# A change to a kernel

A Trainium2 kernel in raw Bass. Each change is traced through the code before it is run; then its result is given, and at the end why.

## The inputs

From the reference program:

~~~python
D_MODEL = 1024
BATCH = 1
SEQ = 256
DEPTH = 2
N_MIXERS = 4
N_PER_MIXER = tuple((DEPTH - m + N_MIXERS - 1) // N_MIXERS for m in range(N_MIXERS))
PLE_DIM = 256
ROPE_THETA = 10000.0
EPS = 1e-6
Q_BLOCK = 128
D_FF = (-((-8 * D_MODEL) // 3) + 255) // 256 * 256
GLA_HEADS = 4
GLA_DK = D_MODEL // 2
GLA_DV = D_MODEL
GLA_HK = GLA_DK // GLA_HEADS
GLA_HV = GLA_DV // GLA_HEADS
GLA_RANK = 16
GLA_TAU = 16.0
GLA_CHUNK = 64
GLA_IN = 2 * GLA_DK + 2 * GLA_DV + 2 * GLA_RANK
DIFF_HEAD_DIM = 64
DIFF_HEADS = D_MODEL // (2 * DIFF_HEAD_DIM)
DIFF_IN = 3 * D_MODEL
SSD_D_INNER = 2 * D_MODEL
SSD_HEAD_DIM = 64
SSD_HEADS = SSD_D_INNER // SSD_HEAD_DIM
SSD_GROUPS = 8
SSD_STATE = 128
SSD_CONV = 5
SSD_CHUNK = 128
SSD_CONV_DIM = SSD_D_INNER + 2 * SSD_GROUPS * SSD_STATE
SSD_IN = SSD_D_INNER + SSD_CONV_DIM + 2 * SSD_HEADS
DIL_PAIRS = ((128, 1), (512, 4), (2048, 16))
DIL_GROUPS = len(DIL_PAIRS)
DIL_HEADS = 16
DIL_HEAD_DIM = 64
DIL_WIDTH = DIL_HEADS * DIL_HEAD_DIM
def setup_inputs(seed=0):
    out = dict(first_inputs(seed))
    for name, value in second_inputs(seed + 1).items():
        if name != "x":
            out[name + "_2"] = value
    return out
def setup_inputs(seed=0):
    import zlib
    import numpy as np
    out = dict(_drawn_inputs(seed))
    spreads = {}
    factors = {'ple_norm': 4.369,
     'gla_b_gate_f': 8.0,
     'gla_b_gate_b': 8.0,
     'diff_lam_q1': 4.683,
     'diff_lam_k1': 6.922,
     'diff_lam_q2': 3.745,
     'diff_lam_k2': 6.36,
     'norm_g_2': 4.069,
     'q_norm_g_2': 8.0,
     'k_norm_g_2': 8.0}
    for name, (base, spread) in spreads.items():
        noise = np.random.default_rng([zlib.crc32(name.encode()), seed]).standard_normal(out[name].shape)
        drawn = base * np.exp(spread * noise) if base else spread * noise
        out[name] = jnp.asarray(drawn.astype(out[name].dtype))
    for name, factor in factors.items():
        out[name] = (out[name] * factor).astype(out[name].dtype)
    return out
~~~

## The kernel

This version passes the check below. Parts that the changes do not touch are left out, as marked.

~~~python
import math
from contextlib import ExitStack
import numpy as np
import concourse.bass as bass
from concourse import mybir
from concourse.alu_op_type import AluOpType as ALU
F32 = mybir.dt.float32
F32R = mybir.dt.float32r
U32 = mybir.dt.uint32
ACT = mybir.ActivationFunctionType
AXX = mybir.AxisListType.X
P = 128
SEQ, D = 256, 1024
TT = SEQ // P
KT = D // P
NW = 512
EPS = 1e-6
FF = (-((-8 * D) // 3) + 255) // 256 * 256
FKT = FF // P
FT = FF // 256
PLE = 256
HALF = D // 2
GLA_H, GLA_HK, GLA_HV, GLA_C, GLA_R = 4, 128, 256, 64, 16
GLA_K = GLA_H * GLA_HK
DF_H, DF_HD = 8, 64
LAMBDA_INIT = 0.8 - 0.6 * math.exp(-0.3)
MB_H, MB_HD = 16, 64
# ... lines 28 to 35 stand in the diff
TILES += [IN] * 6 + OUT + LAYER
DF_OUT = DF_IN + 6
FFN_IN1 = DF_OUT + 4
FFN_OUT1 = FFN_IN1 + FT
PLE1 = FFN_OUT1 + 2
CV_IN = PLE1 + 4
TILES += [IN] * 8 + [IN] * 2
CV_OUT = CV_IN + 8
MB_IN = CV_OUT + 2
TILES += [IN] * 8 + OUT
MB_OUT = MB_IN + 8
END = [0]
# ... lines 48 to 60 stand in the diff
    for _step, _at in (("scores", _u), ("soft", _u + 1), ("aT", _u + 2)):
        _steps.setdefault(_at, []).append((_step, _h))
for _n, _u in enumerate(((6, 5, 6, 8, 9), (8, 10, 12, 13, 14), (13, 15, 16, 17, 18), (18, 17, 18, 19, 20))):
    for _step, _at in zip((("sums", _n), ("rope", _n), ("add", _n), ("qkT", 2 * _n), ("qkT", 2 * _n + 1)), _u):
# ... lines 65 to 82 left out
C_NORM, C_GLA, C_DF, C_QG, C_KG, C_CONV, N_COLS = 0, 64, 66, 67, 68, 69, 69 + KT * CONV_K
K_ID, K_TRI, K_MASK, K_COS, K_SIN, K_DIST, N_CONST = 0, 128, 384, 640, 768, 896, 896 + 384
R_GQ, R_GK, R_LAM, N_ROWS = 0, 128, 256, 512
T_BANKS = (4, 5, 6, 7)
class Count:
    def __init__(self, sem):
        self.sem, self.value, self.turn, self.rate = sem, {}, None, {}
    def up(self, name, by=1):
        self.value[name] = self.value.get(name, 0) + by
        return self.value[name]
    def wait(self, eng, name, value):
        if self.turn is not None:
            eng.wait_ge(self.sem(name), self.turn * self.rate[name] + value)
        elif value > 0:
            eng.wait_ge(self.sem(name), value)
    def enter(self, turn, rate):
        self.turn, self.rate, self.before = turn, rate, dict(self.value)
    def leave(self, turns):
        for name, value in self.value.items():
# ... lines 102 to 105 left out
def build(nc, stream, x, p, cols_d, rows_d, consts_d, wgate_d, out):
    ctx = ExitStack()
    with ctx:
        def sb(name, shape, dt=F32, scope=ctx):
            return scope.enter_context(nc.sbuf_tensor(name, shape, dt))
        sems = {}
        def sem(name):
            if name not in sems:
                sems[name] = ctx.enter_context(nc.semaphore(name))
            return sems[name]
        bank = [ctx.enter_context(nc.psum_tensor(f"bank{b}", [P, NW], F32)) for b in range(8)]
        raw = sb("raw", [P, RAW, 2 * NW])
# ... lines 118 to 120 left out
        X = (sb("x_hi", [P, KT, SEQ], F32R), sb("x_lo", [P, KT, SEQ], F32R))
        Y = (sb("y_hi", [P, KT, SEQ], F32R), sb("y_lo", [P, KT, SEQ], F32R))
        PT = (sb("p_hi", [P, 2, SEQ], F32R), sb("p_lo", [P, 2, SEQ], F32R))
        p_tok = sb("p_tok", [P, 2, TT, PLE])
        cols = sb("cols", [P, N_COLS])
        consts = sb("consts", [P, N_CONST])
        rows = sb("rows", [P, N_ROWS])
        junk = sb("junk", [P, NW])
# ... lines 129 to 132 left out
        rstd_q = sb("rstd_q", [P, TT])
        ident = consts[:, K_ID:K_ID + P]
# ... lines 135 to 137 left out
        qk_tok = sb("gla_qk_tok", [P, 2, TT, GLA_K], scope=s)
        la = sb("gla_log_a", [P, TT, 2 * GLA_K], scope=s)
        qkT = sb("gla_qkT", [P, 2, GLA_H * SEQ], scope=s)
        qE = sb("gla_qE", [P, 2, GLA_H * SEQ], scope=s)
        kE = sb("gla_kE", [P, 2, GLA_H * SEQ], scope=s)
        gv = sb("gla_v", [P, TT, D], scope=s)
        gr = sb("gla_r", [P, TT, D], scope=s)
        gtmp = sb("gla_tmp", [P, 4, NW], scope=s)
        wg = sb("gla_wgate", [33, 2 * GLA_K], scope=s)
        zt = sb("gla_z_tok", [P, TT, 2 * GLA_R], scope=s)
        zT = sb("gla_zT", [33, SEQ], scope=s)
        decay = sb("gla_decay", [P, 2, GLA_H * 4], scope=s)
        oss = sb("gla_oss", [P, 3, TT * GLA_H], scope=s)
        s.close()
        kD = qk_tok[:, :, :, :].rearrange("p a t n -> p a (t n)")
        kDt = la[:, :, :].rearrange("p t n -> p (t n)").rearrange("p (d t n) -> p d t n", d=2, t=TT)
        probs = qkT[:, 0, :].rearrange("p (t n) -> p t n", t=TT)
        st_even = kE[:, :, :].rearrange("p a n -> p (a n)").rearrange("p (s n) -> p s n", n=GLA_HV)
        st_odd = gtmp[:, :, :].rearrange("p a n -> p (a n)").rearrange("p (s n) -> p s n", n=GLA_HV)
        states = (st_even, st_odd)
        grown = gtmp[:, :, :].rearrange("p (e a) n -> p e (a n)", e=2)
# ... lines 159 to 199 left out
        mo = sb("mb_o", [P, TT, D], scope=s)
        ms2 = sb("mb_s", [P, 2, 3 * P], scope=s)
# ... lines 202 to 217 stand in the diff
            with sp.Fori(1, UNITS // RAW) as i:
                for u in range(RAW):
                    sp.wait_ge(sem("w_lo"), i * RAW + (u - RAW + 1))
                    sp.dma_start(raw[:, u, :], stream[i * RAW + u]).then_inc(sem(f"raw{u}"), 16)
            for n in range(UNITS // RAW * RAW, UNITS):
                sp.wait_ge(sem("w_lo"), n - RAW + 1)
                sp.dma_start(raw[:, n % RAW, :], stream[n]).then_inc(sem(f"raw{n % RAW}"), 16)
            for half in range(2):
                sp.wait_ge(sem("h_new"), 28 + 2 * (half + 1))
                sp.dma_start(out.rearrange("(t p) d -> p t d", p=P)[:, :, half * HALF:(half + 1) * HALF],
                             h[:, :, half * HALF:(half + 1) * HALF]).then_inc(sem("out_done"), 16)
            sp.wait_ge(sem("out_done"), 32)
        @block.gpsimd
        def _(pool):
# ... lines 232 to 235 left out
            def power(src, mean, dst, n, scale, eps=EPS):
                step(nc.gpsimd.tensor_scalar(mean, src, scale, eps, ALU.mult, ALU.add))
                return nc.gpsimd.tensor_tensor(dst, mean, neg_half[:, 0:n], ALU.pow)
            def row_norm(j):
# ... lines 240 to 242 left out
                c.wait(pool, "pool_step", c.up("pool_step"))
                power(ms[:, j, 0, :], ms[:, j, 1, :], rstd[:, j, :], TT, 1.0 / D).then_inc(sem("rstd"), 1)
            nc.gpsimd.memset(neg_half[:, :], -0.5).then_inc(sem("pool_step"), 1)
            c.wait(pool, "pool_step", c.up("pool_step"))
            row_norm(0)
# ... lines 248 to 255 stand in the diff
                pool.wait_ge(sem("df_ss"), TT * (m + 1))
                dst, by = (dqr[:, m // 3, :], DF_HD ** 0.5) if m in (0, 3) else (dss[:, 2, :], 1.0)
                power(dss[:, 0, :], dss[:, 1, :], dst, TT * 8, by * by / DF_HD, by * by * EPS)\
                    .then_inc(sem("df_rstd"), 1)
            def df_cos(m):
                for k in range(TT):
                    xt = dtok[:, m % 2, k, :].rearrange("p (a e) -> p a e", a=4)
                    pool.wait_ge(sem("df_swap"), TT * m + k + 1)
                    nc.gpsimd.tensor_tensor(xt, xt, rot[:, (0, 1, 1, 0)[m], 0, k, :].unsqueeze(1).to_broadcast([P, 4, P]),
                                            ALU.mult).then_inc(sem("df_cos"), 1)
# ... lines 266 to 288 left out
            for t in range(4):
                pool.wait_ge(sem("mb_ss"), TT * (t + 1))
                power(mss[:, 0, :], mss[:, 1, :], mss[:, 2, :], TT * 8, 1.0 / MB_HD).then_inc(sem("mb_rstd"), 1)
        @block.scalar
        def _(act):
            c = Count(sem)
            pos = [0]
            A = nc.scalar.activation
            def split_to(end):
                for u in range(pos[0], min(end, UNITS)):
# ... lines 299 to 311 stand in the diff
                    last.then_inc(sem("lhs_hi"), 1)
            def norm_gain(j):
                return lambda kt: cols[:, C_NORM + j * KT + kt:C_NORM + j * KT + kt + 1]
            def mixer_lhs(j, dst, out):
                split_to(END[out + 4] - 1 + AHEAD + 1)
                lhs_hi(dst, norm_gain(j), (4, 5))
                squares(j, 0)
                split_to(END[out + 4] + 1 + AHEAD)
                lhs_hi(dst, norm_gain(j), (6, 7))
                squares(j, 1)
            def squares(j, half):
                if j:
                    act.wait_ge(sem("h_new"), 4 * (j - 1) + 2 * (half + 1))
                for t in range(TT):
                    c.wait(act, "stats", c.value.get("stats", 0))
                    A(junk[:, :], h[:, t, half * HALF:(half + 1) * HALF], ACT.Square,
                      accum_out=stats[:, j, half, t:t + 1]).then_inc(sem("stats"), 1)
                    c.up("stats")
            def next_lhs(j, dst, tile):
                first = tile + 1
                split_to(END[first] + 2 + AHEAD)
                lhs_hi(dst, norm_gain(j), (4, 5))
                squares(j, 0)
                split_to(END[first + 1] + 1 + AHEAD)
                lhs_hi(dst, norm_gain(j), (6, 7))
                squares(j, 1)
            def evacuate(tile, j, dst, width, signal, func=ACT.Copy, scale=None):
                split_to(END[tile + 1] + AHEAD)
                act.wait_ge(sem("rstd"), j + 1)
                c.wait(act, "w_used", END[tile + 1])
# ... lines 342 to 399 stand in the diff
                    for k in range(TT):
                        A(sg[:, (t - tin) % 2, k, :], bank[2 * (t % 2) + k][:, 0:256], ACT.Silu,
                          scale=rstd[:, j, k:k + 1]).then_inc(sem("ffn_silu"), 1)
                        c.up("ffn_silu")
# ... lines 404 to 576 left out
        def _(dve):
            c = Count(sem)
            pos = [0]
            V = nc.vector
# ... lines 581 to 594 stand in the diff
                            .then_inc(sem("lhs"), 1)
                        continue
                    for k in range(2):
                        last = V.scalar_tensor_tensor(dst[1][:, kt + k, :], bank[b][:, k * SEQ:(k + 1) * SEQ],
# ... lines 599 to 601 left out
            def norm_gain(j):
                return lambda kt: cols[:, C_NORM + j * KT + kt:C_NORM + j * KT + kt + 1]
            def residual(tile, half):
                split_to(END[tile + 1] + AHEAD - 2)
                c.wait(dve, "w_used", END[tile + 1])
                for t in range(TT):
                    V.tensor_tensor(h[:, t, half * HALF:(half + 1) * HALF], h[:, t, half * HALF:(half + 1) * HALF],
                                    bank[2 * (tile % 2) + t][:, :], ALU.add).then_inc(sem("h_new"), 1)
            def mixer_out(tile, j, dst):
                residual(tile, 0)
                split_to(END[tile + 1] + 2 + AHEAD)
                lhs_lo(dst, norm_gain(j), (4, 5))
                residual(tile + 1, 1)
                split_to(END[tile + 2] + 1 + AHEAD)
                lhs_lo(dst, norm_gain(j), (6, 7))
            def parts_out(out, j, dst):
                residual(out + 2, 0)
                split_to(END[out + 4] - 1 + AHEAD)
                lhs_lo(dst, norm_gain(j), (4, 5))
# ... lines 621 to 640 stand in the diff
                edge = GLA_C - 1 if d == 0 else 0
                V.tensor_copy(decay[:, d, :], grown[:, 0, :].rearrange("p (a i) -> p a i", i=GLA_C)[:, :, edge])\
                    .then_inc(sem("gla_gated"), 1)
                dve.wait_ge(sem("gla_gated"), 4 * d + 3)
                V.tensor_tensor(kD[:, d, :].rearrange("p (a i) -> p a i", i=GLA_C),
# ... lines 646 to 698 stand in the diff
                def product(t):
                    split_to(END[t + 1] + AHEAD)
                    for k in range(TT):
                        c.wait(dve, "ffn_silu", c.up("ffn_silu"))
                        V.scalar_tensor_tensor(mid[:, (t - tin) % 2, k, :], bank[2 * (t % 2) + k][:, 256:512],
                                               rstd[:, j, k:k + 1], sg[:, (t - tin) % 2, k, :],
                                               ALU.mult, ALU.mult).then_inc(sem("ffn_mid"), 1)
                def parts(t, kt, at):
# ... lines 707 to 749 left out
                                        gated[:, k, :], ALU.add).then_inc(sem("h_new"), 1)
# ... lines 751 to 972 left out
        def _(pe):
# ... lines 974 to 976 left out
            def claim(b):
                if b in free:
                    c.wait(pe, *free[b])
            def product(tile, lhs, signal, kt0=0, need=None, hooks=(), width=NW, by=1, beside=None, part=None):
# ... lines 981 to 983 left out
                for k in range(n):
# ... lines 985 to 996 left out
                    for t in range(TT):
                        for kk in range(each):
                            kt = kt0 + 2 * k + kk
                            for i, (a, w) in enumerate(((0, whi), (0, wlo), (1, whi))):
                                last = T.matmul(bank[pair + t][:, 0:width],
                                                lhs[a][:, kt, t * P:(t + 1) * P],
                                                w[:, u % RING, kk * width:(kk + 1) * width],
                                                start=part != 1 and k == kk == i == 0,
                                                stop=part != 0 and k == n - 1 and kk == each - 1 and i == 2)
                    last.then_inc(sem("w_used"), 1)
# ... lines 1007 to 1019 stand in the diff
                    free[b] = ("lhs", c.up("lhs"))
                    need.append(free[b])
                return need
            def h_T(half, version):
                pe.wait_ge(sem("h_new"), 4 * (version - 1) + 2 * (half + 1))
                return lhs_T(h, (4, 5) if half == 0 else (6, 7))
            def parts(tile, lhs, need, beside, version=None):
                got = []
                for part in range(2):
                    for t in range(2):
                        hooks = [(1, lambda: got.extend(h_T(0, version)))] if version and part == t == 1 else ()
                        product(tile + 2 * part + t, lhs, "h_new" if part else None, kt0=4 * part, part=part,
                                need=need if t == 0 else None, beside=beside, hooks=hooks)
                return got
            def chained(tile, lhs, signal, version, need=None, hooks=()):
                got = []
# ... lines 1036 to 1044 stand in the diff
                for t in range(TT):
                    last = T.transpose(bank[4][0:32, t * P:(t + 1) * P], zt[:, t, :], ident)
                last.then_inc(sem("gla_zT_filled"), 1)
                free[4] = ("gla_zT", 1)
            def pre_gates():
                pe.wait_ge(sem("gla_zT"), 1)
                pe.wait_ge(sem("gla_ones"), 1)
                pe.wait_ge(sem("wg_in"), 16)
                for g in range(4):
                    claim(T_BANKS[g])
                    T.matmul(bank[T_BANKS[g]][:, :], zT[0:33, (g % 2) * P:(g % 2 + 1) * P],
                             wg[0:33, (g // 2) * GLA_K:(g // 2 + 1) * GLA_K], start=True, stop=True)\
                        .then_inc(sem("gla_pre"), 1)
                    free[T_BANKS[g]] = ("gla_la", g + 1)
            def qk_T():
                pe.wait_ge(sem("gla_in"), 6)
                for g in range(4):
                    claim(T_BANKS[g])
                    for k in range(2):
                        for t in range(TT):
                            hd = 2 * (g % 2) + k
                            last = T.transpose(bank[T_BANKS[g]][:, k * SEQ + t * P:k * SEQ + (t + 1) * P],
# ... lines 1067 to 1076 stand in the diff
                            hd = 2 * (g % 2) + k
                            last = T.matmul(bank[T_BANKS[g]][:, k * SEQ + t * P:k * SEQ + (t + 1) * P],
                                            la[:, t, d * GLA_K + hd * P:d * GLA_K + (hd + 1) * P],
# ... lines 1080 to 1098 stand in the diff
                        last = T.matmul(bank[T_BANKS[g]][:, hd * P:(hd + 1) * P], kE[:, d, at], qE[:, d, at],
# ... lines 1100 to 1132 stand in the diff
                             if (ch > 0 if d == 0 else ch < 3)]
                    for n, (ch, d) in enumerate(inter):
                        r = (ch % 2) * GLA_C
                        last = T.matmul(bank[b][r:r + GLA_C, at],
# ... lines 1137 to 1164 stand in the diff
                def mid_T(t):
                    b = T_BANKS[(t - tin) % 2]
                    c.wait(pe, "ffn_mid", TT * (t - tin + 1) + TT * FT * n)
# ... lines 1168 to 1371 left out
def _units(w, tiles):
    k = w.shape[0]
    return np.concatenate([w[:, t].reshape(k // 256, 2, P, NW).transpose(0, 2, 1, 3).reshape(k // 256, P, 2 * NW)
                           for t in tiles])
def _plain(n):
    return [slice(t, t + NW) for t in range(0, n, NW)]
def _ordered(width, *tiles):
    return [slice(t * width, (t + 1) * width) for t in tiles]
def _parts(w):
    return np.concatenate([_units(w[k:k + HALF], _plain(D)) for k in (0, HALF)])
# ... lines 1382 to 1385 left out
def _constants():
    i = np.arange(P)
    same = (i[:, None] // GLA_C) == (i[None, :] // GLA_C)
    up = same & (i[:, None] <= i[None, :])
    down = same & (i[:, None] >= i[None, :])
    strict = same & (i[:, None] > i[None, :])
    half = DF_HD // 2
# ... lines 1393 to 1401 left out
def kernel(**inputs):
# ... lines 1403 to 1405 left out
    gla = a["gla_w_in"][0]
    z = gla[:, 3 * D:3 * D + 2 * GLA_R].reshape(KT, P, 2 * GLA_R).transpose(1, 0, 2).reshape(P, -1)
    first = np.zeros((1, P, 2 * NW), np.float32)
    first[0, :, :z.shape[1]] = z
    def layer(n):
        gate, proj = _units(a["ple_w_gate"][n], _plain(D)), _units(a["ple_w_proj"][n], _plain(D))
# ... lines 1412 to 1418 stand in the diff
    norms = [a["norm_mix"][0], a["norm_ffn"][0], a["ple_norm"][0], a["norm_mix"][1], a["norm_ffn"][1],
             a["ple_norm"][1], a["norm_g_2"][0], a["norm_g_2"][1]]
    cols = np.concatenate(
# ... lines 1422 to 1439 left out
~~~

## The check

Each version is built for the chip and then run in the instruction-level simulator with its race detector on. The run must end, and the outputs must be finite and agree with the reference within bounds. A version can fail by a data race, a semaphore race, a deadlock, NaN or inf, wrong values, a read of memory that it has not written, or a refusal by the build. The simulator fills memory that was never written with NaN and refuses most reads of bytes that still belong to an earlier tile.

## Change 1, to the kernel above

~~~diff
--- before.py
+++ after.py
@@ -28,8 +28,8 @@
 CONV_K = 3
 IN, OUT = KT // 2, [KT // 4] * 4
 LAYER = [IN] * FT + [FKT // 2] * 2 + [IN, 1] * 2
-TILES = [1] + [IN] * 6 + [IN] * 2 + LAYER
-GLA_IN, GLA_OUT, FFN_IN0 = 0, 7, 9
+TILES = [1] + [IN] * 6 + OUT + LAYER
+GLA_IN, GLA_OUT, FFN_IN0 = 0, 7, 11
 FFN_OUT0 = FFN_IN0 + FT
 PLE0 = FFN_OUT0 + 2
 DF_IN = PLE0 + 4
@@ -48,13 +48,20 @@
 for _n in TILES:
     END.append(END[-1] + _n)
 UNITS = END[-1]
+Z_COLS = 2 * GLA_R * KT
 RAW, RING = 4, 8
 AHEAD = 6
-def plan(first, tiles, steps):
+def plan(first, tiles, steps, ends_first=False):
     base = END[first]
     found = [(base + u, 1, n, step, arg) for u, row in steps.items() for n, (step, arg) in enumerate(row)]
-    found += [(END[first + t + 1], 2, 0, "tile", t) for t in range(tiles)]
+    found += [(END[first + t + 1], 0 if ends_first else 2, 0, "tile", t) for t in range(tiles)]
     return [(u, step, arg) for u, _, _, step, arg in sorted(found, key=lambda x: x[:3])]
+GLA_PLAN = plan(GLA_IN, 7, {
+    3: [("zT", 0)], 4: [("gates", 0)], 6: [("expabs", 0)], 7: [("ln", 0)], 10: [("qkT", 0)],
+    11: [("cumulate", 0)], 12: [("cumulate", 1)], 14: [("kDT", 0)], 15: [("kDT", 1), ("scores", 0)],
+    16: [("scores", 1)], 17: [("states", 0)], 19: [("states", 1), ("out", 0)], 20: [("y", 0)],
+    21: [("out", 1)], 22: [("states", 2), ("y", 1)], 23: [("states", 3)], 24: [("half", 0), ("out", 2)],
+    25: [("out", 3)], 26: [("y", 2), ("y", 3)], 28: [("half", 1)]}, ends_first=True)
 _steps = {1: [("second", 0)], 21: [("av", _h) for _h in range(4)] + [("osq", 0)], 25: [("av", 4), ("av", 5)],
           26: [("av", 6), ("av", 7), ("osq", 1)], 23: [("norm", 0)], 24: [("half", 0)]}
 for _h, _u in enumerate((14, 15, 17, 18, 20, 21, 22, 23)):
@@ -202,16 +209,25 @@
         mp = sb("mb_p", [P, 4, 3 * P], scope=s)
         mpT = sb("mb_pT", [P, 3, 3 * P], scope=s)
         s.close()
+        O_BANK = (4, 4, 4, 7)
+        GLA_Y_BANKS = (((5, 6), 0), ((7, 4), 4))
+        def gla_gain(kt):
+            return cols[:, C_GLA + kt % 2:C_GLA + kt % 2 + 1]
         block = ctx.enter_context(nc.Block())
         def layer(n):
             return (FFN_IN0, FFN_OUT0, PLE0) if n == 0 else (FFN_IN1, FFN_OUT1, PLE1)
         @block.sync
         def _(sp):
-            sp.dma_start(h[:, :, :], x.rearrange("(t p) d -> p t d", p=P)).then_inc(sem("x_in"), 16)
-            sp.dma_start(consts[:, :], consts_d).then_inc(sem("consts_in"), 16)
-            sp.dma_start(cols[:, :], cols_d).then_inc(sem("cols_in"), 16)
-            for u in range(RAW):
+            sp.dma_start(ident, consts_d[:, K_ID:K_ID + P]).then_inc(sem("ident_in"), 16)
+            for half in range(2):
+                at = slice(half * HALF, (half + 1) * HALF)
+                sp.dma_start(h[:, :, at], x.rearrange("(t p) d -> p t d", p=P)[:, :, at]).then_inc(sem(f"x_in{half}"), 16)
+                if half == 0:
+                    sp.dma_start(cols[:, :], cols_d).then_inc(sem("cols_in"), 16)
+                    sp.dma_start(raw[:, 0, 0:Z_COLS], stream[0][:, 0:Z_COLS]).then_inc(sem("raw0"), 16)
+            for u in range(1, RAW):
                 sp.dma_start(raw[:, u, :], stream[u]).then_inc(sem(f"raw{u}"), 16)
+            sp.dma_start(consts[:, P:], consts_d[:, P:]).then_inc(sem("consts_in"), 16)
             sp.dma_start(wg[:, :], wgate_d).then_inc(sem("wg_in"), 16)
             sp.dma_start(p_tok[:, :, :, :], p.rearrange("l (t p) d -> p l t d", p=P)).then_inc(sem("p_in"), 16)
             sp.dma_start(rows[:, :], rows_d.to_broadcast([P, N_ROWS])).then_inc(sem("rows_in"), 16)
@@ -248,8 +264,11 @@
             pool.wait_ge(sem("rstd"), 1)
             nc.gpsimd.tensor_scalar(rstd_q[:, :], rstd[:, 0, :], GLA_HK ** -0.5, None, ALU.mult)\
                 .then_inc(sem("rstd_q"), 1)
-            pool.wait_ge(sem("gla_sq"), TT * GLA_H)
-            power(oss[:, 0, :], oss[:, 1, :], oss[:, 2, :], TT * GLA_H, 1.0 / GLA_HV).then_inc(sem("gla_rstd"), 1)
+            for hd in range(GLA_H):
+                pool.wait_ge(sem("gla_sq"), TT * (hd + 1))
+                both = slice(hd, TT * GLA_H, GLA_H)
+                power(oss[:, 0, both], oss[:, 1, both], oss[:, 2, both], TT, 1.0 / GLA_HV)\
+                    .then_inc(sem("gla_rstd"), 1)
             for j in (1, 2, 3):
                 row_norm(j)
             def df_power(m):
@@ -299,13 +318,14 @@
                     c.wait(act, f"raw{u % RAW}", 16 * (u // RAW + 1))
                     if u >= RING:
                         c.wait(act, "w_used", u - RING + 1)
-                    w = 256 if u == 0 else 2 * NW
+                    w = Z_COLS if u == 0 else 2 * NW
                     A(whi[:, u % RING, 0:w], raw[:, u % RAW, 0:w], ACT.Copy).then_inc(sem("w_hi"), 1)
                 pos[0] = max(pos[0], min(end, UNITS))
-            def lhs_hi(dst, gain, banks):
-                for b in banks:
+            def lhs_hi(dst, gain, banks, kt0=None):
+                kt0 = 2 * (banks[0] - T_BANKS[0]) if kt0 is None else kt0
+                for n, b in enumerate(banks):
                     c.wait(act, "lhs_filled", c.up("lhs_filled"))
-                    kt = 2 * (b - T_BANKS[0])
+                    kt = kt0 + 2 * n
                     for k in range(2):
                         scale = 1.0 if gain is None else gain(kt + k)
                         last = A(dst[0][:, kt + k, :], bank[b][:, k * SEQ:(k + 1) * SEQ], ACT.Copy, scale=scale)
@@ -342,58 +362,76 @@
                 for t in range(TT):
                     A(dst(t), bank[2 * (tile % 2) + t][:, 0:width], func,
                       scale=(scale if scale is not None else rstd[:, j, :])[:, t:t + 1]).then_inc(sem(signal), 1)
+            split_to(1)
             act.wait_ge(sem("cols_in"), 16)
-            act.wait_ge(sem("x_in"), 16)
-            lhs_hi(X, norm_gain(0), (4, 5, 6, 7))
+            lhs_hi(X, norm_gain(0), (4, 5))
+            split_to(2)
+            lhs_hi(X, norm_gain(0), (6, 7))
+            split_to(3)
+            act.wait_ge(sem("x_in0"), 16)
+            act.wait_ge(sem("x_in1"), 16)
             squares(0, 0)
+            split_to(4)
             squares(0, 1)
-            evacuate(GLA_IN, 0, lambda t: zt[:, t, :], 2 * GLA_R, "gla_in")
-            act.wait_ge(sem("rstd_q"), 1)
-            evacuate(GLA_IN + 1, 0, lambda t: qk_tok[:, 0, t, :], NW, "gla_in", scale=rstd_q)
-            evacuate(GLA_IN + 2, 0, lambda t: qk_tok[:, 1, t, :], NW, "gla_in")
-            for g in range(4):
-                act.wait_ge(sem("gla_pre"), g + 1)
-                A(gtmp[:, g, :], bank[T_BANKS[g]][:, :], ACT.Abs).then_inc(sem("gla_abs"), 1)
-            for g in range(4):
-                act.wait_ge(sem("gla_abs"), g + 1)
-                A(gtmp[:, g, :], gtmp[:, g, :], ACT.Exp, scale=-1.0).then_inc(sem("gla_expabs"), 1)
-            for g in range(4):
-                act.wait_ge(sem("gla_expabs"), g + 1)
-                A(gtmp[:, g, :], gtmp[:, g, :], ACT.Ln, bias=1.0).then_inc(sem("gla_ln"), 1)
-            evacuate(GLA_IN + 3, 0, lambda t: gv[:, t, 0:NW], NW, "gla_in")
-            for g in range(4):
-                act.wait_ge(sem("gla_qkT_filled"), g + 1)
-                A(qkT[:, g // 2, (g % 2) * NW:(g % 2 + 1) * NW], bank[T_BANKS[g]][:, :], ACT.Copy)\
-                    .then_inc(sem("gla_qkT"), 1)
-            evacuate(GLA_IN + 4, 0, lambda t: gv[:, t, NW:2 * NW], NW, "gla_in")
-            for g in range(4):
-                act.wait_ge(sem("gla_cum"), g + 1)
-                if g == 2:
-                    act.wait_ge(sem("gla_gated"), 4)
-                for e, sign in enumerate((1.0, -1.0)):
-                    A(grown[:, e, (g % 2) * NW:(g % 2 + 1) * NW], bank[T_BANKS[g]][:, :], ACT.Exp, scale=sign)\
-                        .then_inc(sem("gla_exp"), 1)
-            evacuate(GLA_IN + 5, 0, lambda t: gr[:, t, 0:NW], NW, "gla_in", func=ACT.Silu)
-            for g in range(4):
-                act.wait_ge(sem("gla_kDt_filled"), g + 1)
-                A(kDt[:, g // 2, g % 2, :], bank[T_BANKS[g]][:, :], ACT.Copy).then_inc(sem("gla_kDt"), 1)
-            evacuate(GLA_IN + 6, 0, lambda t: gr[:, t, NW:2 * NW], NW, "gla_in", func=ACT.Silu)
-            for g in range(4):
-                act.wait_ge(sem("gla_head"), 2 * (g // 2) + 2)
-                for k in range(2):
-                    c.wait(act, "gla_sq", c.value.get("gla_sq", 0))
-                    hd = 2 * (g // 2) + k
-                    A(junk[:, 0:GLA_HV], bank[2 * (g % 2) + g // 2][:, k * GLA_HV:(k + 1) * GLA_HV], ACT.Square,
-                      accum_out=oss[:, 0, (g % 2) * GLA_H + hd:(g % 2) * GLA_H + hd + 1]).then_inc(sem("gla_sq"), 1)
-                    c.up("gla_sq")
-            lhs_hi(Y, lambda kt: cols[:, C_GLA + kt % 2:C_GLA + kt % 2 + 1], T_BANKS)
+            def gla_tile(t):
+                half = slice((t - 3) // 2 * NW, ((t - 3) // 2 + 1) * NW)
+                if t == 0:
+                    evacuate(GLA_IN, 0, lambda k: zt[:, k, :], 2 * GLA_R, "gla_in")
+                elif t <= 2:
+                    act.wait_ge(sem("rstd_q"), 1)
+                    evacuate(GLA_IN + t, 0, lambda k: qk_tok[:, t - 1, k, :], NW, "gla_in",
+                             scale=rstd_q if t == 1 else None)
+                elif t % 2 == 1:
+                    evacuate(GLA_IN + t, 0, lambda k: gv[:, k, half], NW, "gla_in")
+                else:
+                    evacuate(GLA_IN + t, 0, lambda k: gr[:, k, half], NW, "gla_in", func=ACT.Silu)
+            for u, step, arg in GLA_PLAN:
+                split_to(u + AHEAD + 1)
+                if step == "tile":
+                    gla_tile(arg)
+                elif step == "gates":
+                    for g in range(4):
+                        act.wait_ge(sem("gla_pre"), g + 1)
+                        A(gtmp[:, g, :], bank[T_BANKS[g]][:, :], ACT.Abs).then_inc(sem("gla_abs"), 1)
+                elif step == "expabs":
+                    for g in range(4):
+                        act.wait_ge(sem("gla_abs"), g + 1)
+                        A(gtmp[:, g, :], gtmp[:, g, :], ACT.Exp, scale=-1.0).then_inc(sem("gla_expabs"), 1)
+                elif step == "ln":
+                    for g in range(4):
+                        act.wait_ge(sem("gla_expabs"), g + 1)
+                        A(gtmp[:, g, :], gtmp[:, g, :], ACT.Ln, bias=1.0).then_inc(sem("gla_ln"), 1)
+                elif step == "qkT":
+                    for g in range(4):
+                        act.wait_ge(sem("gla_qkT_filled"), g + 1)
+                        A(qkT[:, g // 2, (g % 2) * NW:(g % 2 + 1) * NW], bank[T_BANKS[g]][:, :], ACT.Copy)\
+                            .then_inc(sem("gla_qkT"), 1)
+                elif step == "cumulate":
+                    for g in (2 * arg, 2 * arg + 1):
+                        act.wait_ge(sem("gla_cum"), g + 1)
+                        act.wait_ge(sem("gla_la"), 4)
+                        if arg:
+                            act.wait_ge(sem("gla_gated"), 4)
+                        for e, sign in enumerate((1.0, -1.0)):
+                            A(grown[:, e, (g % 2) * NW:(g % 2 + 1) * NW], bank[T_BANKS[g]][:, :], ACT.Exp, scale=sign)\
+                                .then_inc(sem("gla_exp"), 1)
+                elif step == "kDT":
+                    for g in (2 * arg, 2 * arg + 1):
+                        act.wait_ge(sem("gla_kDt_filled"), g + 1)
+                        A(kDt[:, arg, g % 2, :], bank[T_BANKS[g]][:, :], ACT.Copy).then_inc(sem("gla_kDt"), 1)
+                elif step == "out":
+                    act.wait_ge(sem("gla_head"), arg + 1)
+                    for t in range(TT):
+                        c.wait(act, "gla_sq", c.value.get("gla_sq", 0))
+                        A(junk[:, 0:GLA_HV], bank[O_BANK[arg]][:, t * GLA_HV:(t + 1) * GLA_HV], ACT.Square,
+                          accum_out=oss[:, 0, t * GLA_H + arg:t * GLA_H + arg + 1]).then_inc(sem("gla_sq"), 1)
+                        c.up("gla_sq")
+                elif step == "half":
+                    lhs_hi(Y, gla_gain, *GLA_Y_BANKS[arg])
             def ffn(n, src):
                 tin, tout, tple = layer(n)
                 j = 3 * n + 1
-                if n == 0:
-                    next_lhs(j, src, tin - 2)
-                else:
-                    mixer_lhs(j, src, tin - 4)
+                mixer_lhs(j, src, tin - 4)
                 def tile(t):
                     split_to(END[t + 1] + AHEAD)
                     c.wait(act, "w_used", END[t + 1])
@@ -581,14 +619,15 @@
             def split_to(end):
                 for u in range(pos[0], min(end, UNITS)):
                     c.wait(dve, "w_hi", u + 1)
-                    w = 256 if u == 0 else 2 * NW
+                    w = Z_COLS if u == 0 else 2 * NW
                     V.tensor_tensor(wlo[:, u % RING, 0:w], raw[:, u % RAW, 0:w],
                                     whi[:, u % RING, 0:w].bitcast(F32), ALU.subtract).then_inc(sem("w_lo"), 1)
                 pos[0] = max(pos[0], min(end, UNITS))
-            def lhs_lo(dst, gain, banks):
-                for b in banks:
+            def lhs_lo(dst, gain, banks, kt0=None):
+                kt0 = 2 * (banks[0] - T_BANKS[0]) if kt0 is None else kt0
+                for n, b in enumerate(banks):
                     c.wait(dve, "lhs_hi", c.up("lhs_hi"))
-                    kt = 2 * (b - T_BANKS[0])
+                    kt = kt0 + 2 * n
                     if gain is None:
                         V.tensor_tensor(dst[1][:, kt:kt + 2, :], bank[b][:, :].rearrange("p (k s) -> p k s", k=2),
                                         dst[0][:, kt:kt + 2, :].bitcast(F32), ALU.subtract)\
@@ -621,20 +660,15 @@
                 residual(out + 3, 1)
                 split_to(END[out + 4] + 1 + AHEAD)
                 lhs_lo(dst, norm_gain(j), (6, 7))
+            V.memset(zT[32:33, :], 1.0).then_inc(sem("gla_ones"), 1)
+            split_to(1)
             dve.wait_ge(sem("cols_in"), 16)
-            lhs_lo(X, norm_gain(0), T_BANKS)
-            V.memset(zT[32:33, :], 1.0).then_inc(sem("gla_ones"), 1)
-            split_to(END[2] + AHEAD)
-            dve.wait_ge(sem("gla_zT_filled"), 1)
-            V.tensor_copy(zT[0:32, :], bank[4][0:32, 0:SEQ]).then_inc(sem("gla_zT"), 1)
-            split_to(END[3] + AHEAD)
-            for g in range(4):
-                dve.wait_ge(sem("gla_ln"), g + 1)
-                V.scalar_tensor_tensor(la[:, g % 2, (g // 2) * GLA_K:(g // 2 + 1) * GLA_K], bank[T_BANKS[g]][:, :],
-                                       0.0, gtmp[:, g, :], ALU.min, ALU.subtract).then_inc(sem("gla_la"), 1)
-            split_to(END[5] + AHEAD)
-            dve.wait_ge(sem("gla_qkT"), 4)
-            for d in range(2):
+            lhs_lo(X, norm_gain(0), (4, 5))
+            split_to(2)
+            lhs_lo(X, norm_gain(0), (6, 7))
+            split_to(4)
+            def gla_grown(d):
+                dve.wait_ge(sem("gla_qkT"), 4)
                 dve.wait_ge(sem("gla_exp"), 4 * (d + 1))
                 V.tensor_tensor(qE[:, d, :], qkT[:, 0, :], grown[:, 0, :], ALU.mult).then_inc(sem("gla_gated"), 1)
                 V.tensor_tensor(kE[:, d, :], qkT[:, 1, :], grown[:, 1, :], ALU.mult).then_inc(sem("gla_gated"), 1)
@@ -646,53 +680,74 @@
                                 kE[:, d, :].rearrange("p (a i) -> p a i", i=GLA_C),
                                 decay[:, d, :].unsqueeze(2).to_broadcast([P, GLA_H * 4, GLA_C]), ALU.mult)\
                     .then_inc(sem("gla_gated"), 1)
-            V.memset(probs, 0.0).then_inc(sem("gla_zero"), 1)
-            split_to(END[7] + AHEAD - 2)
-            dve.wait_ge(sem("gla_zero"), 1)
-            for g in range(4):
-                dve.wait_ge(sem("gla_scores"), g + 1)
-                if g >= 2:
-                    dve.wait_ge(sem("gla_probs"), g - 1)
-                d, t = divmod(g, 2)
-                mask = consts[:, K_MASK + d * P:K_MASK + (d + 1) * P].bitcast(U32).unsqueeze(1)\
-                    .to_broadcast([P, GLA_H, P])
-                V.copy_predicated(probs[:, t, :].rearrange("p (a i) -> p a i", a=GLA_H), mask,
-                                  bank[T_BANKS[g]][:, :].rearrange("p (a i) -> p a i", a=GLA_H))\
-                    .then_inc(sem("gla_probs"), 1)
-            for hd in range(GLA_H):
+            def gla_probs(d):
+                if d == 0:
+                    dve.wait_ge(sem("gla_gated"), 8)
+                    V.memset(probs, 0.0).then_inc(sem("gla_zero"), 1)
+                    dve.wait_ge(sem("gla_zero"), 1)
+                    dve.wait_ge(sem("consts_in"), 16)
+                for t in range(TT):
+                    g = 2 * d + t
+                    dve.wait_ge(sem("gla_scores"), g + 1)
+                    if d:
+                        dve.wait_ge(sem("gla_probs"), g - 1)
+                    mask = consts[:, K_MASK + d * P:K_MASK + (d + 1) * P].bitcast(U32).unsqueeze(1)\
+                        .to_broadcast([P, GLA_H, P])
+                    V.copy_predicated(probs[:, t, :].rearrange("p (a i) -> p a i", a=GLA_H), mask,
+                                      bank[T_BANKS[g]][:, :].rearrange("p (a i) -> p a i", a=GLA_H))\
+                        .then_inc(sem("gla_probs"), 1)
+            def gla_states(hd):
                 st = states[hd % 2]
-                def dec(d, ch, hd=hd):
+                def dec(d, ch):
                     return decay[:, d, hd * 4 + ch:hd * 4 + ch + 1]
                 base = 6 * hd
-                dve.wait_ge(sem("gla_u"), 4 * (hd + 1))
+                dve.wait_ge(sem("gla_u"), 3 * (hd + 1))
                 if hd >= 2:
                     dve.wait_ge(sem("gla_head"), hd - 1)
-                V.tensor_copy(st[:, 0, :], bank[4][:, 0:256]).then_inc(sem("gla_state"), 1)
-                V.tensor_copy(st[:, 3, :], bank[7][:, 0:256]).then_inc(sem("gla_state"), 1)
+                V.tensor_copy(st[:, 0, :], bank[5][:, 0:256]).then_inc(sem("gla_state"), 1)
+                V.tensor_copy(st[:, 3, :], bank[6][:, 256:512]).then_inc(sem("gla_state"), 1)
                 dve.wait_ge(sem("gla_state"), base + 1)
-                V.scalar_tensor_tensor(st[:, 1, :], st[:, 0, :], dec(0, 1), bank[6][:, 0:256], ALU.mult, ALU.add)\
+                V.scalar_tensor_tensor(st[:, 1, :], st[:, 0, :], dec(0, 1), bank[7][:, 0:256], ALU.mult, ALU.add)\
                     .then_inc(sem("gla_state"), 1)
                 dve.wait_ge(sem("gla_state"), base + 2)
-                V.scalar_tensor_tensor(st[:, 4, :], st[:, 3, :], dec(1, 2), bank[5][:, 0:256], ALU.mult, ALU.add)\
+                V.scalar_tensor_tensor(st[:, 4, :], st[:, 3, :], dec(1, 2), bank[6][:, 0:256], ALU.mult, ALU.add)\
                     .then_inc(sem("gla_state"), 1)
                 dve.wait_ge(sem("gla_state"), base + 3)
-                V.scalar_tensor_tensor(st[:, 2, :], st[:, 1, :], dec(0, 2), bank[4][:, 256:512], ALU.mult, ALU.add)\
+                V.scalar_tensor_tensor(st[:, 2, :], st[:, 1, :], dec(0, 2), bank[5][:, 256:512], ALU.mult, ALU.add)\
                     .then_inc(sem("gla_state"), 1)
                 dve.wait_ge(sem("gla_state"), base + 4)
-                V.scalar_tensor_tensor(st[:, 5, :], st[:, 4, :], dec(1, 1), bank[6][:, 256:512], ALU.mult, ALU.add)\
+                V.scalar_tensor_tensor(st[:, 5, :], st[:, 4, :], dec(1, 1), bank[7][:, 256:512], ALU.mult, ALU.add)\
                     .then_inc(sem("gla_state"), 1)
-            dve.wait_ge(sem("gla_rstd"), 1)
-            dve.wait_ge(sem("gla_in"), 14)
-            for g in range(4):
-                for k in range(2):
-                    hd, t = 2 * (g // 2) + k, g % 2
-                    V.scalar_tensor_tensor(gr[:, t, hd * GLA_HV:(hd + 1) * GLA_HV],
-                                           bank[2 * t + g // 2][:, k * GLA_HV:(k + 1) * GLA_HV],
-                                           oss[:, 2, t * GLA_H + hd:t * GLA_H + hd + 1],
-                                           gr[:, t, hd * GLA_HV:(hd + 1) * GLA_HV], ALU.mult, ALU.mult)\
-                        .then_inc(sem("gla_y"), 1)
-            lhs_lo(Y, lambda kt: cols[:, C_GLA + kt % 2:C_GLA + kt % 2 + 1], T_BANKS)
-            mixer_out(GLA_OUT, 1, X)
+            def gla_y(hd):
+                dve.wait_ge(sem("gla_rstd"), hd + 1)
+                dve.wait_ge(sem("gla_in"), 10 + 4 * (hd // 2))
+                for t in range(TT):
+                    at = slice(hd * GLA_HV, (hd + 1) * GLA_HV)
+                    V.scalar_tensor_tensor(gr[:, t, at], bank[O_BANK[hd]][:, t * GLA_HV:(t + 1) * GLA_HV],
+                                           oss[:, 2, t * GLA_H + hd:t * GLA_H + hd + 1], gr[:, t, at],
+                                           ALU.mult, ALU.mult).then_inc(sem("gla_y"), 1)
+            for u, step, arg in GLA_PLAN:
+                split_to(u + AHEAD)
+                if step == "zT":
+                    dve.wait_ge(sem("gla_zT_filled"), 1)
+                    V.tensor_copy(zT[0:32, :], bank[4][0:32, 0:SEQ]).then_inc(sem("gla_zT"), 1)
+                elif step == "ln":
+                    for g in range(4):
+                        dve.wait_ge(sem("gla_ln"), g + 1)
+                        V.scalar_tensor_tensor(la[:, g % 2, (g // 2) * GLA_K:(g // 2 + 1) * GLA_K],
+                                               bank[T_BANKS[g]][:, :], 0.0, gtmp[:, g, :], ALU.min, ALU.subtract)\
+                            .then_inc(sem("gla_la"), 1)
+                elif step == "cumulate":
+                    gla_grown(arg)
+                elif step == "scores":
+                    gla_probs(arg)
+                elif step == "states":
+                    gla_states(arg)
+                elif step == "y":
+                    gla_y(arg)
+                elif step == "half":
+                    lhs_lo(Y, gla_gain, *GLA_Y_BANKS[arg])
+            parts_out(GLA_OUT, 1, X)
             def ffn(n, src):
                 tin, tout, tple = layer(n)
                 j = 3 * n + 1
@@ -1007,13 +1062,14 @@
                 if signal is not None:
                     for t in range(TT):
                         free[pair + t] = (signal, c.up(signal, by))
-            def lhs_T(src, banks):
+            def lhs_T(src, banks, kt0=None):
                 need = []
-                for b in banks:
+                kt0 = 2 * (banks[0] - T_BANKS[0]) if kt0 is None else kt0
+                for n, b in enumerate(banks):
                     claim(b)
                     for k in range(2):
                         for t in range(TT):
-                            kt = 2 * (b - T_BANKS[0]) + k
+                            kt = kt0 + 2 * n + k
                             last = T.transpose(bank[b][:, k * SEQ + t * P:k * SEQ + (t + 1) * P],
                                                src[:, t, kt * P:(kt + 1) * P], ident)
                     last.then_inc(sem("lhs_filled"), 1)
@@ -1036,9 +1092,11 @@
                 product(tile, lhs, signal, need=need, hooks=hooks)
                 product(tile + 1, lhs, signal, hooks=[(2, lambda: got.extend(h_T(0, version)))])
                 return got
-            pe.wait_ge(sem("consts_in"), 16)
-            pe.wait_ge(sem("x_in"), 16)
-            need = lhs_T(h, T_BANKS)
+            pe.wait_ge(sem("ident_in"), 16)
+            pe.wait_ge(sem("x_in0"), 16)
+            need = lhs_T(h, (4, 5))
+            pe.wait_ge(sem("x_in1"), 16)
+            need += lhs_T(h, (6, 7))
             def z_T():
                 pe.wait_ge(sem("gla_in"), 2)
                 claim(4)
@@ -1067,10 +1125,10 @@
                                                qk_tok[:, g // 2, t, hd * P:(hd + 1) * P], ident)
                     last.then_inc(sem("gla_qkT_filled"), 1)
                     free[T_BANKS[g]] = ("gla_qkT", g + 1)
-            def cumulate():
+            def cumulate(d):
                 pe.wait_ge(sem("gla_la"), 4)
-                for g in range(4):
-                    d = g // 2
+                pe.wait_ge(sem("consts_in"), 16)
+                for g in (2 * d, 2 * d + 1):
                     claim(T_BANKS[g])
                     for k in range(2):
                         for t in range(TT):
@@ -1080,19 +1138,19 @@
                                             consts[:, K_TRI + d * P:K_TRI + (d + 1) * P], start=True, stop=True)
                     last.then_inc(sem("gla_cum"), 1)
                     free[T_BANKS[g]] = ("gla_exp", 2 * (g + 1))
-            def kD_T():
-                pe.wait_ge(sem("gla_gated"), 8)
-                for g in range(4):
-                    d, t = divmod(g, 2)
+            def kD_T(d):
+                pe.wait_ge(sem("gla_gated"), 4 * (d + 1))
+                for t in range(TT):
+                    g = 2 * d + t
                     claim(T_BANKS[g])
                     for hd in range(GLA_H):
                         last = T.transpose(bank[T_BANKS[g]][:, hd * P:(hd + 1) * P],
                                            kD[:, d, hd * SEQ + t * P:hd * SEQ + (t + 1) * P], ident)
                     last.then_inc(sem("gla_kDt_filled"), 1)
                     free[T_BANKS[g]] = ("gla_kDt", g + 1)
-            def gla_scores():
-                for g in range(4):
-                    d, t = divmod(g, 2)
+            def gla_scores(d):
+                for t in range(TT):
+                    g = 2 * d + t
                     claim(T_BANKS[g])
                     for hd in range(GLA_H):
                         at = slice(hd * SEQ + t * P, hd * SEQ + (t + 1) * P)
@@ -1100,33 +1158,33 @@
                                         start=True, stop=True)
                     last.then_inc(sem("gla_scores"), 1)
                     free[T_BANKS[g]] = ("gla_probs", g + 1)
-            pe.wait_ge(*[sem(need[3][0]), need[3][1]])
-            product(GLA_IN, X, "gla_in", width=2 * GLA_R)
-            stages = {1: z_T, 2: pre_gates, 3: qk_T, 4: cumulate, 5: kD_T, 6: gla_scores}
-            for t in range(1, 7):
-                product(GLA_IN + t, X, "gla_in", hooks=[(2, stages[t])])
             def gla_u(hd):
-                plan = ((4, 0, 0, 0), (4, 1, 0, 2), (5, 0, 1, 2), (6, 0, 0, 1), (6, 1, 1, 1), (7, 0, 1, 3))
-                for b in T_BANKS:
+                if hd == 0:
+                    pe.wait_ge(sem("gla_kDt"), 4)
+                if hd % 2 == 0:
+                    pe.wait_ge(sem("gla_in"), 8 + 2 * hd)
+                for b in (5, 6, 7):
                     claim(b)
-                for n, (b, at, d, ch) in enumerate(plan):
+                order = ((5, 0, 0, 0), (5, 1, 0, 2), (6, 0, 1, 2), (7, 0, 0, 1), (7, 1, 1, 1), (6, 1, 1, 3))
+                for n, (b, at, d, ch) in enumerate(order):
                     t, r = ch // 2, (ch % 2) * GLA_C
+                    if n == 5:
+                        pe.wait_ge(sem("gla_u"), 3 * hd + 1)
                     last = T.matmul(bank[b][:, at * GLA_HV:(at + 1) * GLA_HV],
                                     kDt[r:r + GLA_C, d, t, hd * P:(hd + 1) * P],
                                     gv[r:r + GLA_C, t, hd * GLA_HV:(hd + 1) * GLA_HV], start=True, stop=True)
-                    if n == len(plan) - 1 or plan[n + 1][0] != b:
+                    if n in (2, 4, 5):
                         last.then_inc(sem("gla_u"), 1)
-                for b, after in ((4, 5), (5, 4), (6, 6), (7, 2)):
+                for b, after in ((5, 5), (6, 4), (7, 6)):
                     free[b] = ("gla_state", 6 * hd + after)
             def gla_o(hd):
                 st = states[hd % 2]
+                b = O_BANK[hd]
                 pe.wait_ge(sem("gla_state"), 6 * (hd + 1))
                 pe.wait_ge(sem("gla_probs"), 4)
-                at = slice((hd % 2) * GLA_HV, (hd % 2 + 1) * GLA_HV)
+                claim(b)
                 for t in range(TT):
-                    b = 2 * t + hd // 2
-                    if hd % 2 == 0:
-                        claim(b)
+                    at = slice(t * GLA_HV, (t + 1) * GLA_HV)
                     T.matmul(bank[b][:, at], probs[:, t, hd * P:(hd + 1) * P],
                              gv[:, t, hd * GLA_HV:(hd + 1) * GLA_HV], start=True, stop=True)
                     inter = [(ch, d) for ch in (2 * t, 2 * t + 1) for d in range(2)
@@ -1137,28 +1195,37 @@
                                         qE[:, d, hd * SEQ + ch * GLA_C:hd * SEQ + (ch + 1) * GLA_C],
                                         st[:, ch - 1 if d == 0 else 5 - ch, :], start=False, stop=True,
                                         skip_group_check=True)
-                    if t == TT - 1:
-                        last.then_inc(sem("gla_head"), 1)
-            pe.wait_ge(sem("gla_kDt"), 4)
-            pe.wait_ge(sem("gla_in"), 14)
-            gla_u(0)
-            for hd in range(GLA_H):
-                if hd + 1 < GLA_H:
-                    gla_u(hd + 1)
-                gla_o(hd)
-            for t in range(TT):
-                for pair in range(2):
-                    free[2 * t + pair] = ("gla_y", 4 * pair + 2 * t + 2)
-            pe.wait_ge(sem("gla_y"), 8)
-            need = lhs_T(gr, T_BANKS)
-            got = []
-            product(GLA_OUT, Y, None, need=need)
-            for t in range(TT):
-                free[2 * (GLA_OUT % 2) + t] = ("h_new", t + 1)
-            product(GLA_OUT + 1, Y, None, hooks=[(2, lambda: got.extend(h_T(0, 1)))])
-            for t in range(TT):
-                free[2 * ((GLA_OUT + 1) % 2) + t] = ("h_new", TT + t + 1)
-            c.up("h_new", 4)
+                last.then_inc(sem("gla_head"), 1)
+                free[b] = ("gla_y", 2 * hd + 2)
+            gla_halves = [None] * 4
+            def gla_beside(u):
+                for at, step, arg in GLA_PLAN:
+                    if at != u:
+                        continue
+                    if step == "zT":
+                        z_T()
+                    elif step == "gates":
+                        pre_gates()
+                    elif step == "qkT":
+                        qk_T()
+                    elif step == "cumulate":
+                        cumulate(arg)
+                    elif step == "kDT":
+                        kD_T(arg)
+                    elif step == "scores":
+                        gla_scores(arg)
+                    elif step == "states":
+                        gla_u(arg)
+                    elif step == "out":
+                        gla_o(arg)
+                    elif step == "half":
+                        pe.wait_ge(sem("gla_y"), 4 * (arg + 1))
+                        gla_halves[2 * arg:2 * arg + 2] = lhs_T(gr, *GLA_Y_BANKS[arg])
+            c.wait(pe, *need[3])
+            product(GLA_IN, X, "gla_in", width=2 * GLA_R)
+            for t in range(1, 7):
+                product(GLA_IN + t, X, "gla_in", beside=gla_beside)
+            got = parts(GLA_OUT, Y, gla_halves, gla_beside, 1)
             def ffn(n, src, got):
                 tin, tout, tple = layer(n)
                 other = Y if src is X else X
@@ -1412,7 +1479,7 @@
         return [_units(a["ffn_w_in"][n], _grouped(2 * FF, 2, 256)), _units(a["ffn_w_out"][n], _plain(D)),
                 gate[:KT // 2], proj[:1], gate[KT // 2:], proj[1:]]
     stream = np.concatenate(
-        [first, _units(gla, _plain(3 * D)), _units(a["gla_w_out"][0], _plain(D))] + layer(0)
+        [first, _units(gla, _ordered(NW, 0, 1, 2, 4, 3, 5)), _parts(a["gla_w_out"][0])] + layer(0)
         + [_units(a["diff_w_in"][0], _ordered(NW, 0, 2, 3, 1, 4, 5)), _parts(a["diff_w_out"][0])] + layer(1)
         + [_units(a["conv_w_in_2"][0], _grouped(4 * D, 4, P)), _units(a["conv_w_out_2"][0], _plain(D)),
            _units(a["attn_w_in_2"][0], _ordered(NW, 0, 2, 4, 1, 3, 5, 6, 7)), _parts(a["attn_w_out_2"][0])])
~~~

### Trace

1. Hunks in order.
- TILES: GLA output becomes `OUT` (4 tiles of 2 units), `FFN_IN0` = 11.
- `Z_COLS` = 256; `plan` gains `ends_first`; new `GLA_PLAN`.
- `O_BANK` = (4,4,4,7), `GLA_Y_BANKS`, `gla_gain`; loads split into `ident_in`, `x_in0/1`, narrowed `raw0`, later `consts_in`.
- Pool: `power` per head on strided `oss`; `gla_rstd` counts to 4.
- ACT: `lhs_hi` with `kt0`; GLA steps driven by the plan; `mixer_lhs` for both layers.
- DVE: same, new banks in `gla_states`, `gla_y` per head, `parts_out`.
- PE: `cumulate`, `kD_T`, `gla_scores` per direction; `gla_u` on banks 5-7; `gla_o` on `O_BANK`; `gla_beside`; `parts`.
- Host: tile order (0,1,2,4,3,5), `_parts` for `gla_w_out`.

2. Units. END = 0,1,5,9,13,17,21,25,27,29,31,33. END[11] = 33 equals the old END[9]. Tile events sit at 1,5,9,13,17,21,25, before other steps of the same unit. `gla_in` counts 2 per tile: z 2, q 4, k 6, v0 8, r0 10, v1 12, r1 14. Column blocks are q 0, k 1, v 2-3, r 4-5, so the host order gives q,k,v0,r0,v1,r1; `half` for t = 3,4,5,6 is 0,0,1,1, matching. `gla_u` waits 8 (hd 0) and 12 (hd 2); `gla_y` waits 10 and 14; all agree.

3. Start-up. `raw[:, 0, 0:256]` is loaded and read only at width 256. `ident` is behind `ident_in`; `K_TRI` and `K_MASK` readers wait `consts_in`. `row_norm` lines 240-242 are left out. The line of `product` that calls `beside` is left out; the argument is taken as the unit number.

4. Cycles. ACT at plan unit u splits units up to u+6, needing `w_used` ≥ u−1; PE needs only results of steps at earlier or equal units whose producers precede. Example: ACT tile 2 (unit 9) gives `gla_in` 6 before `qk_T` at 10. PE `kD_T(0)` at 14 needs `gla_gated` 4 from DVE unit 11. PE `lhs_T` at 28 needs `gla_y` 8 from DVE unit 26, which needs `gla_rstd` 4 after ACT out 3 at 25. No cycle appears in these chains.

5. Bank hand-over. `cumulate(1)` claims 6,7 on `gla_qkT` 3,4; `kD_T(0)` claims 4,5 on `gla_exp` 2,4; `gla_scores(0)` claims 4,5 on `gla_kDt` 1,2; `gla_scores(1)` 6,7 on `gla_kDt` 3,4; `gla_u(0)` 5,6,7 on `gla_probs` 2,3,4. `gla_o(0)` takes bank 4 on `gla_probs` 1, `gla_o(1)` on `gla_y` 2, half 0 takes 5,6 on `gla_state` 23,22, `gla_o(2)` bank 4 on `gla_y` 4, `gla_o(3)` bank 7 on `gla_state` 24, half 1 takes 7,4 on `gla_y` 8,6. ACT squares precede each `gla_y` through `gla_sq` and `gla_rstd`. Each claim names the last reader.

6. `gla_u` placement. (d,ch) to bank: (0,0) 5 low, (0,2) 5 high, (1,2) 6 low, (0,1) 7 low, (1,1) 7 high, (1,3) 6 high. DVE reads st0 from 5 low, st3 from 6 high, st1 from 7 low, st4 from 6 low, st2 from 5 high, st5 from 7 high: consistent. Bank 6 gets n = 2 (rows 0-63) and n = 5 (rows 64-127). The Trainium skill, "PSUM — Partial Sum Buffer", states that different row tiles must not write one bank at once. `pe.wait_ge(sem("gla_u"), 3 * hd + 1)` waits for the increment on n = 2, which separates them. Last readers 5→5, 6→4, 7→6 fit `free`.

7. `gla_o` accumulation. Both t share one bank. t = 0 finishes its `start=False` matmuls before t = 1's `start=True` clears the bits; data stay. t = 1 writes 128 partitions, setting bits for its columns. The row tile is the full K of 128 throughout; values hold.

8. Alias `kD` over `qk_tok`: written after `gla_qkT` 4, which follows all transposes; tile 2 was evacuated earlier. `grown` over `gtmp`: ACT waits `gla_la` 4, and `gla_gated` 4 for arg 1. `probs` over `qkT[:, 0]`: memset waits `gla_gated` 8. These three close.

9. Alias `kDt` over `la`. The flat free index of `la` is t·1024 + d·512 + column; that of `kDt` is d·1024 + t·512 + column. So `kDt[:, 0, t, :]` covers `la[:, 0, t*512:(t+1)*512]`: the ACT copy g = 1 overwrites `la[:, 0, 512:1024]`, which `cumulate(1)` reads as lhsT (t = 0, d = 1). Previously `kD_T` waited `gla_gated` 8, which implied `gla_cum` 4. Now `kD_T(0)` waits only 4. Is the read ordered? ACT runs step cumulate 1 (unit 12) with `act.wait_ge(sem("gla_cum"), g + 1)` for g = 2,3 before its kDT 0 step (unit 14). The wait for 4 precedes the copy on the same queue, and the increment rides on the last matmul of the group. That wait closes it.

10. Alias `st_even` over `kE`. `gla_states(0)` waits `gla_u` 3; those matmuls came after claims on `gla_probs` 2-4, which follow `gla_scores` 4, the last `kE` readers. `st_odd` over `grown`: DVE reads of `grown` end at `gla_gated` 7, and `gla_probs(0)` waited 8. States 2 and 3 wait `gla_head` 1 and 2. All ordered.

11. `gla_scores(d)` reads `kE`, `qE` after `kD_T(d)` waited `gla_gated` 4(d+1) at units 14 and 15, listed before scores. Covered.

12. Pool `power`. Operands `oss[:, e, hd:8:4]` are [128, 2] in SBUF, legal for GpSimd. Head hd reads columns hd and 4+hd, written at `gla_sq` 2hd+1, 2hd+2; the wait is 2(hd+1). Later heads touch other columns. `neg_half[:, 0:2]` is set earlier.

13. `junk`. Out squares wait on the previous `gla_sq`. The first follows `squares(0, 1)`, whose `stats` count is complete before `rstd` 1, waited in `evacuate`. `squares(1, 0)` waits `h_new` 2, downstream of `gla_y` 8 and `gla_sq` 8. Write order is fixed.

14. Y halves and `parts`. `lhs_filled` on PE: X four, half 0 two, half 1 two, then `h_T`; ACT and DVE count in the same order, with `kt0` 0 and 4. Tiles 7-10 use pairs 2,0,2,0; part 1 accumulates on part 0 in banks 0-3, which no GLA step touches now. `gla_halves[0:2]` is filled at 24, before tile 7 (unit 25); `[2:4]` at 28, before tile 9 (unit 29). How `product` indexes `need` is left out. `residual(out + 2, 0)` reads banks 2,3 for tile 9, and `h_new` reaches 4 through `c.up`. `h_T(0, 1)` claims 4,5 on `lhs` values from the halves. `gr` half 0 is transposed after `gla_y` 4, while tile 6 writes columns 512-1023 only.

15. Space: no new SBUF tensor; two more semaphores.

16. Weighing. No printed access lacks an order and no wait cycle was found. The riskiest new access is the ACT write of `kDt[:, 0, 1, :]` over `la` still needed by `cumulate(1)`, closed by `act.wait_ge(sem("gla_cum"), g + 1)` at unit 12; next is the two-row-tile write into bank 6, closed by the `gla_u` wait. The version is expected to pass.

Verdict before the run: it passes the check (chance of passing: 77 in 100).

### Result

The version passed the check.

## Why change 1 passed

A near version failed with a data race:

~~~text
PsumBankConflict: PSUM bank conflict (core 0): PE WRITE(bank6) and the earlier PE WRITE(bank6) both use PSUM bank 6, partitions 0-31, and nothing orders them: the earlier instruction is PE instruction #329 and engine PE is only synchronized with PE instructions through #314. PSUM collision: two Tensor Engine matmuls from different row tiles (stationary operands at SBUF partitions 0 and 64, tiling mode 64x128) write the same PSUM bank quadrant (partitions 0-127 and 0-127) without ordering. The PE array runs different row tiles of one tiling mode concurrently; on trn2 this is NRT error 1004 (PSUM_COLLISION) at 4 or more fp32 columns per matmul and silently wrong sums at 1-2 columns.
[cut]
~~~

From that version to this one:

~~~diff
--- before.py
+++ after.py
@@ -1169,8 +1169,10 @@
                 for n, (b, at, d, ch) in enumerate(order):
                     t, r = ch // 2, (ch % 2) * GLA_C
+                    if n == 5:
+                        pe.wait_ge(sem("gla_u"), 3 * hd + 1)
                     last = T.matmul(bank[b][:, at * GLA_HV:(at + 1) * GLA_HV],
                                     kDt[r:r + GLA_C, d, t, hd * P:(hd + 1) * P],
                                     gv[r:r + GLA_C, t, hd * GLA_HV:(hd + 1) * GLA_HV], start=True, stop=True)
-                    if n in (1, 4, 5):
+                    if n in (2, 4, 5):
                         last.then_inc(sem("gla_u"), 1)
                 for b, after in ((5, 5), (6, 4), (7, 6)):
~~~

The weakest place is bank 6 in `gla_u`. The change packs six products into banks 5, 6 and 7. With `r = (ch % 2) * GLA_C`, bank 5 gets ch 0 and 2 (both r = 0) and bank 7 gets ch 1 twice (both r = 64), but bank 6 gets ch 2 at n = 2 (r = 0) and ch 3 at n = 5 (r = 64): two row tiles into one bank. The deciding rule is in the Trainium skill, "PSUM — Partial Sum Buffer": different row tiles of one tiling mode may not write one bank and quadrant at once, and software must order them. The message states the same rule.

Here the first of three increments per head rides on n = 2, and `pe.wait_ge(sem("gla_u"), 3 * hd + 1)` holds n = 5 until that matmul has completed. The near version incremented at `(1, 4, 5)` and had no wait. Its message names two PE writes to bank 6 with stationary operands at partitions 0 and 64, likely n = 2 and n = 5. The earlier kernel needed no wait, since each of its four banks took one row tile per head. The pass comes from the simulator; the chip was not run.

The trace in hindsight. The forecast was right. Step 6 decided it: it found n = 2 and n = 5 on different row tiles of bank 6 and closed them with the `gla_u` wait, though step 16 ranked it second. Step 7's "The row tile is the full K of 128 throughout" holds on recount, since the stationary and moving operands in `gla_o` span all 128 partitions; Steps 3, 13 and 14 rested on left-out lines (`beside`, `row_norm`, `need`); the pass settles those in the simulator, along with the `kDt` over `la` alias of step 9.

To carry over. When matmul outputs are repacked into fewer PSUM banks, list the operands' start partition for each matmul per bank. Where two row tiles of one tiling mode share a bank and quadrant, check that the later one waits on an increment attached to the earlier matmul or to one after it, directly or through an engine that has waited for it, or that an explicit drain stands between them.
